# A change to a kernel

A Trainium2 kernel in Tile. Each change is traced through the code before it is run; then its result is given, and at the end why.

## The inputs

From the reference program:

~~~python
D_MODEL = 1024
BATCH = 1
SEQ = 128
DEPTH = 2
DEC_BATCH = 1
DEC_SEQ = 512
PAST_LEN = 128
GRID_W = 64
EPS = 1e-6
F32 = jnp.float32
A_HEADS = 4
A_DK = 128
A_DV = 128
A_W = A_HEADS * A_DK
CHUNK = 32
LB_FLOOR = 1e-30
NEG_BIG = -1e30
B_W = 512
B_GROUPS = 4
CONV_W = 3
C_HEADS = 8
C_NOPE = 64
C_ROPE = 32
C_V = 64
C_Q_LORA = 384
C_KV_LORA = 256
ROPE_THETA = 10000.0
Q_BLOCK = 128
D_FF = 2816
N_BRANCH = 3
IN_SIZES = (A_W, A_W, A_W, A_W, A_W, B_W, B_W, B_W, C_Q_LORA, C_KV_LORA + C_ROPE, N_BRANCH * D_MODEL)
IN_COLS = 5 * A_W + 3 * B_W + C_Q_LORA + C_KV_LORA + C_ROPE + N_BRANCH * D_MODEL
kernel_name = 'hybrid_flow_backbone_step'
_drawn_inputs = setup_inputs
def setup_inputs(seed: int = 0) -> dict:
    key = jax.random.key(seed)
    ks = jax.random.split(key, 32)
    def nrm(k, shape, scale):
        return jax.random.normal(k, shape, F32) * scale
    def gain(k, shape):
        return 1.0 + 0.05 * jax.random.normal(k, shape, F32)
    return {
        'x_prompt': nrm(ks[0], (BATCH, SEQ, D_MODEL), 1.0),
        'x_sample': nrm(ks[1], (DEC_BATCH, DEC_SEQ, D_MODEL), 1.0),
        'state_hgrn': nrm(ks[2], (DEC_BATCH, DEPTH, 2, A_HEADS, A_DK, A_DV), 0.5),
        'cache_mla': nrm(ks[3], (DEC_BATCH, DEPTH, PAST_LEN, C_KV_LORA + C_ROPE), 1.0),
        'c': nrm(ks[4], (DEC_BATCH, D_MODEL), 1.0),
        'c_ctx': nrm(ks[5], (D_MODEL,), 1.0),
        'w_ada': nrm(ks[6], (DEPTH, D_MODEL, 6 * D_MODEL), 0.3 * D_MODEL ** -0.5),
        'b_ada': nrm(ks[7], (DEPTH, 6 * D_MODEL), 0.01),
        'norm1': gain(ks[8], (DEPTH, D_MODEL)),
        'w_in': nrm(ks[9], (DEPTH, D_MODEL, IN_COLS), D_MODEL ** -0.5),
        'hgrn_lb_logits': nrm(ks[10], (DEPTH, 2, A_W), 0.5),
        'hgrn_gnorm': gain(ks[11], (DEPTH, A_DV)),
        'w_o_hgrn': nrm(ks[12], (DEPTH, A_W, D_MODEL), A_W ** -0.5),
        'conv_w': nrm(ks[13], (DEPTH, CONV_W, B_W), CONV_W ** -0.5),
        'w_o_conv': nrm(ks[14], (DEPTH, B_W, D_MODEL), B_W ** -0.5),
        'mla_q_norm': gain(ks[15], (DEPTH, C_Q_LORA)),
        'w_q_up': nrm(ks[16], (DEPTH, C_Q_LORA, C_HEADS * (C_NOPE + C_ROPE)), C_Q_LORA ** -0.5),
        'mla_kv_norm': gain(ks[17], (DEPTH, C_KV_LORA)),
        'w_kv_up': nrm(ks[18], (DEPTH, C_KV_LORA, C_HEADS * (C_NOPE + C_V)), C_KV_LORA ** -0.5),
        'w_o_mla': nrm(ks[19], (DEPTH, C_HEADS * C_V, D_MODEL), (C_HEADS * C_V) ** -0.5),
        'w_out': nrm(ks[20], (DEPTH, D_MODEL, D_MODEL), D_MODEL ** -0.5),
        'norm2': gain(ks[21], (DEPTH, D_MODEL)),
        'w_up': nrm(ks[22], (DEPTH, D_MODEL, 2 * D_FF), D_MODEL ** -0.5),
        'ffn_conv_w': nrm(ks[23], (DEPTH, CONV_W, 2 * D_FF), CONV_W ** -0.5),
        'w_down': nrm(ks[24], (DEPTH, D_FF, D_MODEL), D_FF ** -0.5),
        'final_norm': gain(ks[25], (D_MODEL,)),
    }
def setup_inputs(seed=0):
    import zlib
    import numpy as np
    out = dict(_drawn_inputs(seed))
    spreads = {}
    factors = {'state_hgrn': 8.0,
     'cache_mla': 8.0,
     'b_ada': 2.829,
     'hgrn_gnorm': 8.0,
     'mla_q_norm': 8.0,
     'w_q_up': 3.192,
     'norm2': 4.452}
    for name, (base, spread) in spreads.items():
        noise = np.random.default_rng([zlib.crc32(name.encode()), seed]).standard_normal(out[name].shape)
        drawn = base * np.exp(spread * noise) if base else spread * noise
        out[name] = __import__('jax').numpy.asarray(drawn.astype(out[name].dtype))
    for name, factor in factors.items():
        out[name] = (out[name] * factor).astype(out[name].dtype)
    return out
~~~

## The kernel

This version passes the check below. Parts that the changes do not touch are left out, as marked.

~~~python
from contextlib import ExitStack
import concourse.bass as bass
import concourse.tile as tile
from concourse import mybir
from concourse._compat import with_exitstack
F32 = mybir.dt.float32
R32 = mybir.dt.float32r
I32 = mybir.dt.int32
U8 = mybir.dt.uint8
AF = mybir.ActivationFunctionType
ALU = mybir.AluOpType
AX = mybir.AxisListType
P = 128
DEPTH = 2
TC, TS = 128, 512
T = TC + TS
TK = T + P
NCH = T // P
D = 1024
KD = D // P
HA = 4
HC = 8
FF = 2816
NFF = FF // P
EPS = 1e-6
HALF = T // 2
SEGS = (((0, TC, 0), (TC, HALF, 1)), ((HALF, T, 1),))
ALLSEGS = ((0, TC, 0), (TC, T, 1))
LO = 512 - HALF
LEVELS = (1, 2, 4, 8, 16, 32, 64)
# ... lines 31 to 35 left out
NG = 70 + 2 * NFF
@with_exitstack
def hybrid_flow_kernel(ctx: ExitStack, tc: tile.TileContext, a: dict):
    nc = tc.nc
    V, S, G, PE = nc.vector, nc.scalar, nc.gpsimd, nc.tensor
    const = ctx.enter_context(tc.tile_pool(name="const", bufs=1))
    wp = ctx.enter_context(tc.tile_pool(name="wp", bufs=4))
    mp = ctx.enter_context(tc.tile_pool(name="mp", bufs=8))
    small = ctx.enter_context(tc.tile_pool(name="small", bufs=4))
    def cload(name, shape, src, dt=F32):
        t = const.tile(list(shape), dt, name=name)
        nc.sync.dma_start(t, src)
        return t
    def pool_of(name, **kw):
        return tc.tile_pool(name=name, bufs=1, reuse_waits="tile", **kw)
    def psum_of(name):
        return pool_of(name, space=bass.MemoryType.PSUM)
    def tmp_t(name):
        return mp.tile([P, T], F32, tag="xa", name=name, bufs=8)
    def strided(t, off, dims):
        b = t[:]
        return bass.AP(b.tensor, b.offset + off, (tuple(b.ap[0]),) + tuple(dims))
    def half(j):
        return slice(j * HALF, (j + 1) * HALF)
# ... lines 60 to 68 stand in the diff
        else:
            pool, n = keep
            hi = pool.tile([P, cols], R32, tag=f"khi{cols}", name="khi", bufs=n)
            lo = pool.tile([P, cols], R32, tag=f"klo{cols}", name="klo", bufs=n)
        split(raw[:, :cols], hi[:, :cols], lo[:, :cols])
        return hi, lo
    def weights(srcs, keep=None):
        W = []
        for src in srcs:
            n = src.shape[-1] // P
            wh, wl = load_w(src, n * P, keep)
            W += [(wh[:, i * P:(i + 1) * P], wl[:, i * P:(i + 1) * P]) for i in range(n)]
# ... lines 81 to 83 left out
    def product(o, W, X, j):
        n = len(W)
        for k, ((wh, wl), (xh, xl)) in enumerate(zip(W, X, strict=True)):
            PE.matmul(o, wh, xh[:, half(j)], start=(k == 0), stop=False)
            PE.matmul(o, wh, xl[:, half(j)], start=False, stop=False)
            PE.matmul(o, wl, xh[:, half(j)], start=False, stop=(k == n - 1))
    def linear(srcs, X, evict):
        W = weights(srcs)
        for j in range(2):
            o = ps.lin()
# ... lines 94 to 111 stand in the diff
        V.tensor_scalar(out.bitcast(I32), sh, -1, 0x5F3759DF, ALU.mult, ALU.add)
        t = small.tile([P, n], F32, tag="rs_t", name="rs_t")
        for _ in range(3):
            V.tensor_tensor(t, out, out, ALU.mult)
            V.scalar_tensor_tensor(t, t, -0.5, m, ALU.mult, ALU.mult)
            V.scalar_tensor_tensor(out, t, 1.5, out, ALU.add, ALU.mult)
    def rstd_bc(sqs, n, tmp, t0, t1):
        starts = [min(c, t1 - P) for c in range(t0, t1, P)]
        nw = len(starts)
        sums = ps.one()
        for c, s0 in enumerate(starts):
            for i, s in enumerate(sqs):
                PE.matmul(sums[:, 2 * c:2 * c + 2], s[:, s0:s0 + P], ones[:, 0:2],
                          start=(i == 0), stop=(i == len(sqs) - 1))
        m = small.tile([P, NCH], F32, tag="rs_m", name="rs_m")
        V.tensor_scalar(m[:, :nw], sums[:, 0:2 * nw:2], 1.0 / n, EPS, ALU.mult, ALU.add)
        r = small.tile([P, NCH], F32, tag="rs_r", name="rs_r")
        rsqrt_small(r[:, :nw], m[:, :nw], nw)
# ... lines 130 to 213 stand in the diff
    def run(steps, n=None):
        for _ in steps:
            if n is not None:
                n -= 1
                if n <= 0:
                    return
    def ada_scale(l, which):
        sc = modT[l][:, 8 + 24 * which:16 + 24 * which, :]
        V.scalar_tensor_tensor(amul[l][:, which], sc, 1.0,
                               norms[:, l, which].unsqueeze(2).to_broadcast([P, KD, 2]), ALU.add, ALU.mult)
    class Squares:
# ... lines 225 to 228 left out
        def add(self, i, j):
            c = half(j)
            n = self.count[j]
            self.count[j] += 1
            if n < 2:
                S.activation(self.acc[n][:, c], x[i][:, c], AF.Square)
            else:
                s = self.pool.tile([P, HALF], F32, tag="sq", name="sq", bufs=2)
                S.activation(s, x[i][:, c], AF.Square)
                (G if n < KD - 2 else V).tensor_tensor(self.acc[n % 2][:, c], self.acc[n % 2][:, c], s, ALU.add)
        def rstd(self, j):
            dg = self.pool.tile([P, 3 * P], F32, tag="dg", name="dg", bufs=1)
            return rstd_bc(self.acc, D, dg, j * HALF, (j + 1) * HALF)
# ... lines 242 to 248 stand in the diff
            xh, xl = X[i]
            on_pool = i % 2 == 1
            for s0, s1, s in SEGS[j]:
                b0, b1 = s0 - j * HALF, s1 - j * HALF
                sh = modT[l][:, 24 * which + i, s:s + 1]
                V.scalar_tensor_tensor(t[:, b0:b1], x[i][:, s0:s1], amul[l][:, which, i, s:s + 1],
                                       bc[:, b0:b1], ALU.mult, ALU.mult)
                if on_pool:
                    S.activation(t[:, b0:b1], t[:, b0:b1], AF.Identity, bias=sh)
                else:
                    S.activation(xh[:, s0:s1], t[:, b0:b1], AF.Identity, bias=sh)
                    V.scalar_tensor_tensor(xl[:, s0:s1], t[:, b0:b1], sh, xh[:, s0:s1].bitcast(F32),
                                           ALU.add, ALU.subtract)
            if on_pool:
# ... lines 263 to 276 stand in the diff
        F = t640("F", 1, (P, 2, T))
        QK = t640("QK", 2, (P, 4, T))
        vT = t640("vT")
        gs = t640("gs", 2)
        def sig(o, scale=1.0):
            s = hp.tile([P, HALF], F32, tag="sg", name="sg", bufs=3)
            S.activation(s, o, AF.Sigmoid, scale=scale)
            return s
        def query(o, j, c):
            V.scalar_tensor_tensor(q[:, c], o, QSCALE, sig(o), ALU.mult, ALU.mult)
        def forget(d):
            i = d * HA + h
            def ev(o, j, c):
                s1, s2 = sig(o), sig(o, -1.0)
                S.activation(F[:, d, c], s1, AF.Identity, scale=om[:, l, i:i + 1], bias=lbm[:, l, i:i + 1])
                S.activation(QK[:, 2 + d, c], s2, AF.Identity, scale=om[:, l, i:i + 1], bias=lbd[:, l, i:i + 1])
            return ev
        def gate(o, j, c):
            V.scalar_tensor_tensor(gs[:, c], o, gnorm[:, l:l + 1], sig(o), ALU.mult, ALU.mult)
# ... lines 296 to 301 stand in the diff
    def hgrn_scan(l, h, proj, hp, st, y):
        def t640(tag, bufs=1):
            return hp.tile([P, T], F32, tag=tag, name=tag, bufs=bufs)
        q, F, QK, vT, gs = proj
        ksum = t640("kc", 2)
        G.tensor_tensor(ksum, QK[:, 2], QK[:, 3], ALU.add)
        A = t640("A")
        A3 = A.rearrange("p (c t) -> p c t", c=NCH)
        def put(level, o):
            V.copy_predicated(A3, masks[:, level].unsqueeze(1).to_broadcast([P, NCH, P]),
                              o[:, 0:T].rearrange("p (c t) -> p c t", c=NCH))
        Tot = F
        for li, hh in enumerate(LEVELS):
            nb = P // (2 * hh)
            kc = t640("kc", 2)
            S.copy(kc.rearrange("p (b two h) -> p b two h", two=2, h=hh),
                   strided(QK, 2 * T, ((2 * hh, nb * NCH), (T + hh, 2), (1, hh))))
            o = ps.two("sc")
            for c in range(NCH):
                PE.matmul(o[:, c * P:(c + 1) * P], kc[:, c * P:(c + 1) * P],
# ... lines 322 to 325 left out
            V.tensor_tensor(up, up, strided(Tot, 0, ((n, 2), (2, nblk), (0, hh))), ALU.mult)
            dn = strided(QK, 0, dims)
            V.tensor_tensor(dn, dn, strided(Tot, n + 1, ((-n, 2), (2, nblk), (0, hh))), ALU.mult)
            T2 = hp.tile([P, 2, nblk], F32, tag=f"T{hh}", name=f"T{hh}", bufs=1)
            V.tensor_tensor(T2, Tot[:, :, 0:n:2], Tot[:, :, 1:n:2], ALU.mult)
            Tot = T2
            if li == 0:
                S.copy(A, o[:, 0:T])
                o = ps.two("sc")
                for c in range(NCH):
                    PE.matmul(o[:, c * P:(c + 1) * P], ksum[:, c * P:(c + 1) * P], q[:, c * P:(c + 1) * P],
                              start=True, stop=True)
# ... lines 338 to 344 stand in the diff
        S.copy(Vt, o[:, 0:T])
        Sd = [[None] * NCH for _ in range(2)]
        for d in range(2):
            chunks = (0, 1, 2, 3) if d == 0 else (0, 4, 3, 2)
            pt = ps.one()
            for i, c in enumerate(chunks):
                PE.transpose(pt[:, i * P:(i + 1) * P], QK[:, 2 + d, c * P:(c + 1) * P], ident)
            kt = hp.tile([P, 4, P], F32, tag="kc", name="kt", bufs=2)
            S.copy(kt, pt.rearrange("p (c t) -> p c t", c=4))
            pu = ps.one()
            for i, c in enumerate(chunks):
                PE.matmul(pu[:, i * P:(i + 1) * P], kt[:, i], Vt[:, c * P:(c + 1) * P], start=True, stop=True)
            ns = hp.tile([P, 4, P], F32, tag=f"S{d}", name=f"S{d}", bufs=1)
            S.copy(ns[:, 0], pu[:, 0:P])
            nc.sync.dma_start(a["new_state"][l, d, h], ns[:, 0])
            prev = st[:, d * HA + h]
            for i, c in enumerate(chunks):
# ... lines 362 to 364 left out
                V.scalar_tensor_tensor(ns[:, i], prev, Tot[:, d, c:c + 1], pu[:, i * P:(i + 1) * P],
                                       ALU.mult, ALU.add)
                prev = ns[:, i]
            Sd[d][4 if d == 0 else 1] = prev
        po = ps.two("sc")
        for c in range(NCH):
            o = po[:, c * P:(c + 1) * P]
            cc = slice(c * P, (c + 1) * P)
            PE.matmul(o, Vt[:, cc], A[:, cc], start=True, stop=(c == 0))
            if c > 0:
                PE.matmul(o, Sd[0][c], QK[:, 1, cc], start=False, stop=False)
                PE.matmul(o, Sd[1][c], QK[:, 0, cc], start=False, stop=True)
        o = po[:, 0:T]
        sq = t640("kc", 2)
        S.activation(sq, o, AF.Square)
        V.tensor_tensor(y, o, gs, ALU.mult)
        bc = rstd_bc([sq], P, t640("og"), 0, T)
        V.tensor_tensor(y, y, bc, ALU.mult)
    PADW = T + 3
    def conv_tile(l, i, X, cp, ch, y):
        hs = tmp_t("hs")
        linear(w_main(l, G_CONV + 3 * i), X, lambda o, j, c: S.copy(hs[:, c], o))
        def mul_h(o, j, c):
            for s0, s1, s in SEGS[j]:
                V.tensor_tensor(ch[:, 1 + s + s0:1 + s + s1], o[:, s0 - j * HALF:s1 - j * HALF],
                                hs[:, s0:s1], ALU.mult)
        linear(w_main(l, G_CONV + 3 * i + 1), X, mul_h)
        n = PADW - 2
        u = y
        V.tensor_scalar(u, ch[:, 0:n], conv_w[:, l, 0, i:i + 1], None, ALU.mult)
        V.scalar_tensor_tensor(u, ch[:, 1:1 + n], conv_w[:, l, 1, i:i + 1], u, ALU.mult, ALU.add)
        V.scalar_tensor_tensor(u, ch[:, 2:2 + n], conv_w[:, l, 2, i:i + 1], u, ALU.mult, ALU.add)
        def mul_b(o, j, c):
            for s0, s1, s in SEGS[j]:
                V.tensor_tensor(y[:, s + s0:s + s1], o[:, s0 - j * HALF:s1 - j * HALF], y[:, s + s0:s + s1],
                                ALU.mult)
        linear(w_main(l, G_CONV + 3 * i + 2), X, mul_b)
    def merge(l, br, m, X, Y, h_acc, pool, first):
        th = pool.tile([P, T], F32, tag="th", name="th", bufs=2)
        linear(w_main(l, G_GATE + br * KD + m), X,
               lambda o, j, c: S.activation(th[:, c], o, AF.Tanh, scale=0.5))
        if first:
            h_acc[m] = tmp_t("h")
        dst = h_acc[m] if first else th
        linear([a["w_o"][l, br, m]], Y,
               lambda o, j, c: V.scalar_tensor_tensor(dst[:, c], th[:, c], 1.0, o, ALU.add, ALU.mult))
        if not first:
            (V if br == 0 and m >= KD - 2 else G).tensor_tensor(h_acc[m], h_acc[m], th, ALU.add)
    def mla_setup(l, X, kp):
# ... lines 414 to 420 left out
        cc = tmp_t("cc")[:, 0:2 * P].rearrange("p (k t) -> p k t", k=2)
# ... lines 422 to 424 left out
        ck = [tmp_t("ck") for _ in range(2)]
        cq = [tmp_t("cq") for _ in range(3)]
        sk, sq = tmp_t("sk"), tmp_t("sq")
# ... lines 428 to 438 left out
        for g, t, s, first in todo[:3]:
# ... lines 440 to 443 left out
        for (g, t, s, first), W in zip(todo[:3], Ws):
# ... lines 445 to 447 left out
        for g, t, s, first in todo[3:]:
            linear(w_main(l, g), X, lambda o, j, c: ev(o, j, c, t, s, first))
        t1 = tmp_t("t1")
        def rope_keys(o, j, c):
            for s0, s1, s in SEGS[j]:
                src = o[:, s0 - j * HALF:s1 - j * HALF]
# ... lines 454 to 463 left out
        bc = rstd_bc([sk], 256, dg, 0, T)
# ... lines 465 to 468 left out
        bc = rstd_bc([sq], 384, dg, 0, T)
# ... lines 470 to 488 left out
    def mla_values(l, hf, kv, kp):
        wh, wl = load_w(a["w_v"][l, hf], 512)
        Vh = kp.tile([P, TK // P, 4, P], R32, tag="Vh", name="Vh")
        for c0 in range(0, TK // P, 2):
# ... lines 493 to 499 left out
            for c in (c0, c0 + 1):
                for par in range(2):
                    src = o[:, (c - c0) * 256:(c - c0 + 1) * 256].rearrange(
# ... lines 503 to 507 left out
    def mla_keys(l, pair, kv, KT):
        wh, wl = load_w(a["w_k"][l, pair], 256)
# ... lines 510 to 520 left out
    def mla_query(l, hd, CQ, rope, kp):
# ... lines 522 to 527 left out
        def ev(o, j, c):
            S.mul(q[:, c], o, ASCALE)
            s0, s1, _ = SEGS[j][-1]
            V.scalar_tensor_tensor(t2[r:r + 32, s0:s1], o[r + 32:r + 64, s0 - j * HALF:s1 - j * HALF], ASCALE,
                                   sinT[r + 32:r + 64, s0 - TC:s1 - TC], ALU.mult, ALU.mult)
        linear([a["w_q"][l, hd]], CQ, ev)
        V.tensor_tensor(q[r:r + 32, TC:T], q[r:r + 32, TC:T], cosT[r:r + 32], ALU.mult)
        V.tensor_tensor(q[r:r + 32, TC:T], q[r:r + 32, TC:T], t2[r:r + 32, TC:T], ALU.add)
        split(q, qh, ql)
        return qh, ql
    def softmax_block(par, Q, KTp, tq, k0, nk):
# ... lines 539 to 541 left out
        o = ps.two("sc")
        hk = nk // 2 if nk > 512 else nk
        for qq, kk, st, sp in ((qh, kh, True, False), (qh, kl, False, False), (ql, kh, False, True)):
            for j in range(nk // hk):
                PE.matmul(o[:, 512 - hk + j * hk:512 + j * hk], qq[rows, tq * P:(tq + 1) * P],
                          kk[rows, k0 + j * hk:k0 + (j + 1) * hk], start=st, stop=sp)
        s = o[:, 512 - hk:512 - hk + nk]
        nmx = small.tile([P, 1], F32, tag="nmx", name="nmx")
        V.tensor_reduce(nmx, s, axis=AX.X, op=ALU.max, negate=True)
        p = tmp_t("p")
        den = small.tile([P, 1], F32, tag="den", name="den")
        S.activation(p[:, 0:nk], s, AF.Exp, bias=nmx, accum_out=den)
        V.reciprocal(den, den)
        S.mul(p[:, 0:nk], p[:, 0:nk], den)
        return p
    def transpose_block(p, nk, pth, ptl, qcol):
        o = ps.two("pt")
        n = nk // P
        for i in range(n):
            PE.transpose(o[:, i * P:(i + 1) * P], p[:, i * P:(i + 1) * P], ident)
        split(o[:, 0:nk].rearrange("p (c t) -> p c t", c=n),
              pth[:, 0:n, qcol:qcol + P], ptl[:, 0:n, qcol:qcol + P])
    def weigh_values(hd, Vh, pth, ptl, nq, kc0, nkc, y, t0, kp):
        par = hd % 2
        po = ps.one()
        for i in range(nkc):
            for x_, st, sp in ((pth, i == 0, False), (ptl, False, i == nkc - 1)):
                PE.matmul(po[:, 0:nq], Vh[:, kc0 + i, hd % 4], x_[:, i, 0:nq], start=st, stop=sp)
        a0, b0 = (0, 64) if par == 0 else (64, 0)
        tmp = kp.tile([P, HALF], F32, tag="pvt", name="pvt")
        S.copy(tmp[a0:a0 + 64, 0:nq], po[b0:b0 + 64, 0:nq])
        V.tensor_tensor(y[a0:a0 + 64, t0:t0 + nq], po[a0:a0 + 64, 0:nq], tmp[a0:a0 + 64, 0:nq], ALU.add)
    def mla_pair(pair, Qs, KT, Vh, kp, y):
# ... lines 575 to 583 left out
        for par in range(2):
            for i in range(NCH):
# ... lines 586 to 589 left out
                if pend is not None:
                    finish(pend)
                pend = (2 * pair + par, i, p, pts)
        finish(pend)
    def up_half(W, X, o, j):
        product(o[:, LO + j * HALF:LO + (j + 1) * HALF], W, X, j)
    def ffn_conv(l, g, o, fp):
        o = o[:, LO:LO + T]
        u = fp.tile([P, T], F32, tag="u", name="u", bufs=4)
        S.mul(u, o, fconv[:, l, 1, g:g + 1])
        for s0, s1, s in ALLSEGS:
            V.scalar_tensor_tensor(u[:, s0 + 1:s1], o[:, s0:s1 - 1], fconv[:, l, 0, g:g + 1], u[:, s0 + 1:s1],
                                   ALU.mult, ALU.add)
            V.scalar_tensor_tensor(u[:, s0:s1 - 1], o[:, s0 + 1:s1], fconv[:, l, 2, g:g + 1], u[:, s0:s1 - 1],
                                   ALU.mult, ALU.add)
        return u
    def ffn_act(ua, ub, fp):
        S.activation(ua, ua, AF.Silu)
        V.tensor_tensor(ua, ua, ub, ALU.mult)
        fh = fp.tile([P, T], R32, tag="fh", name="fh", bufs=7)
# ... lines 610 to 629 stand in the diff
            for i in range(KD):
                nc.scalar.dma_start(a["x_keep"][i], x[i])
        with pool_of("yp") as yp:
            yB = [yp.tile([P, T + 1], F32, tag="yB", name="yB", bufs=4) for _ in range(4)]
            yC = [yp.tile([P, T], F32, tag="yC", name="yC", bufs=4) for _ in range(4)]
            with pool_of("cp") as cp, pool_of("kp") as kp:
                pad = cp.tile([P, PADW], F32, name="pad")
                for c in (0, TC + 1, PADW - 1):
                    G.memset(pad[:, c:c + 1], 0.0)
                CQ, kv, KT, rope = mla_setup(l, X, kp)
                for pair in range(4):
                    if pair % 2 == 0:
                        Vh = mla_values(l, pair // 2, kv, kp)
                    mla_keys(l, pair, kv, KT)
# ... lines 644 to 655 stand in the diff
            with pool_of("zp") as zp:
                def split_y(br, y):
                    Y = []
                    for t in y:
                        yh = zp.tile([P, T], R32, tag="yh", name="yh", bufs=4)
                        yl = zp.tile([P, T], R32, tag="yl", name="yl", bufs=4)
                        for s0, s1, s in ALLSEGS:
                            off = s if br == 1 else 0
# ... lines 664 to 682 stand in the diff
                            next(todo)
                    for _ in todo:
                        pass
# ... lines 686 to 698 stand in the diff
            for j in range(2):
                for m in both_ways(j):
                    if j == 0:
                        W[m] = weights(w_main(l, G_OUT + m), (wo, 2 * KEEP) if m < KEEP else None)
                        nc.scalar.dma_start(new_x(m), a["xT"][m] if l == 0 else a["x_keep"][m])
                    o = ps.lin()
# ... lines 705 to 722 stand in the diff
                groups = [(s * NFF + j, 2 * j + s) for j in range(k0, k1) for s in range(2)]
                us = []
                def done(g, o):
                    us.append(ffn_conv(l, g, o, fp))
                    if len(us) == 2:
                        Y.append(ffn_act(us[0], us[1], fp))
                        us.clear()
                lead = 3 if pi == 0 else 0
                held = []
                for g, wg in groups[:lead]:
                    W = weights(w_main(l, G_UP + wg))
                    o = ps.two("f")
                    up_half(W, X, o, 0)
                    held.append((g, W, o))
                for g, W, o in held:
                    up_half(W, X, o, 1)
                    done(g, o)
                for i, (g, wg) in enumerate(groups[lead:]):
                    W = weights(w_main(l, G_UP + wg))
                    o = ps.two("f")
                    for j in range(2):
                        up_half(W, X, o, j)
                    done(g, o)
                    run(steps, 2)
                if l == 0 and last:
                    run(steps)
                    ada_scale(1, 0)
                    ada_scale(1, 1)
                W = {}
                for j in range(2):
                    for m in both_ways(j) if last else range(KD):
                        if j == 0:
                            srcs = [a["w_down"][l, m][:, k * P:min(k + 4, k1) * P] for k in range(k0, k1, 4)]
                            W[m] = weights(srcs, (fp, KEEP) if last and m < KEEP else None)
                        f = ps.two("f")
                        run(steps, 1)
                        for jj in ((j,) if last else (0, 1)):
                            o = f[:, 512 * jj:512 * jj + HALF]
                            product(o, W[m], Y, jj)
# ... lines 762 to 784 stand in the diff
    f = np.float32
    g = {k: np.asarray(v) for k, v in inp.items()}
    x = np.concatenate([g["x_prompt"][0], g["x_sample"][0]], axis=0)
    out = {"xT": x.T.reshape(KD, P, T)}
    def cols(w, kt):
        n = w.shape[1] // P
        return w.reshape(kt, P, n, P).transpose(2, 1, 0, 3).reshape(n, P, kt * P)
    swap = np.concatenate([np.arange(8, 16), np.arange(0, 8), np.arange(24, 32), np.arange(16, 24)])
    rope = np.arange(32)
    mains, wos, wqs, wks, wvs, wds, adas = [], [], [], [], [], [], []
    for l in range(DEPTH):
        wi = g["w_in"][l]
        ix = []
        for h in range(HA):
            for s in range(5):
                ix.append(np.arange(P) + s * 512 + h * P)
        for i in range(4):
            for s in (7, 6, 5):
                ix.append(np.arange(P) + s * 512 + i * P)
        ix.append(np.arange(384) + 4096)
        ix.append(np.arange(256) + 4480)
        kr = np.concatenate([rope, swap]) + 4736
        ix += [kr, kr]
        ix.append(np.arange(3072) + 4768)
        up = []
        for j in range(NFF):
            up += [np.arange(P) + j * P, np.arange(P) + FF + j * P]
        main = np.concatenate([wi[:, np.concatenate(ix)], g["w_out"][l], g["w_up"][l][:, np.concatenate(up)]], axis=1)
        main = cols(main, KD)
        mains.append(main.reshape(NG, P, 2, 512).transpose(0, 2, 1, 3))
        wos.append(np.stack([cols(g[k][l], 4) for k in ("w_o_hgrn", "w_o_conv", "w_o_mla")]))
# ... lines 816 to 820 left out
        wqs.append(cols(g["w_q_up"][l][:, np.concatenate(qi)], 3))
        kv = g["w_kv_up"][l].reshape(256, HC, P)
        wks.append(cols(kv[:, :, :64].reshape(256, 512), 2))
        v = kv[:, :, 64:].reshape(2, P, 2, 256)
        wvs.append(v.transpose(2, 1, 0, 3).reshape(2, P, 512))
        wds.append(cols(g["w_down"][l], NFF))
        ad = g["w_ada"][l].reshape(KD, P, 12, 512)
        adas.append(ad.transpose(2, 0, 1, 3))
    out.update(w_main=np.stack(mains), w_o=np.stack(wos), w_q=np.stack(wqs), w_k=np.stack(wks), w_v=np.stack(wvs),
               w_down=np.stack(wds), w_ada=np.stack(adas))
    st = g["state_hgrn"][0]
    out["state"] = st.transpose(0, 3, 1, 2, 4).reshape(DEPTH, P, 8, P)
    ca = g["cache_mla"][0]
    out["cache_c"] = ca[:, :, :256].reshape(DEPTH, P, 2, P).transpose(0, 3, 2, 1)
    cr = ca[:, :, 256:].transpose(0, 2, 1)
    out["cache_r"] = np.concatenate([cr, cr, cr, cr], axis=1)
    out["cT"] = np.stack([g["c_ctx"], g["c"][0]], axis=1).reshape(KD, P, 2).transpose(1, 0, 2)
    out["b_ada"] = g["b_ada"].reshape(DEPTH, 48, P).transpose(2, 0, 1)
    out["norms"] = np.stack([g["norm1"], g["norm2"]], axis=1).reshape(DEPTH, 2, KD, P).transpose(3, 0, 1, 2)
    out["fnorm"] = g["final_norm"].reshape(KD, P).T
    out["lbl"] = g["hgrn_lb_logits"].reshape(DEPTH, 8, P).transpose(2, 0, 1)
    out["gnorm"] = g["hgrn_gnorm"].T
    out["conv_w"] = g["conv_w"].reshape(DEPTH, 3, 4, P).transpose(3, 0, 1, 2)
    out["qn_w"] = g["mla_q_norm"].reshape(DEPTH, 3, P).transpose(2, 0, 1)
    out["kn_w"] = g["mla_kv_norm"].reshape(DEPTH, 2, P).transpose(2, 0, 1)
    out["fconv"] = g["ffn_conv_w"].reshape(DEPTH, 3, 2 * NFF, P).transpose(3, 0, 1, 2)
    out["ident"] = np.eye(P, dtype=f)
    out["sel"] = np.array([[1, 0], [0, 1], [1, 0], [0, 1]], f)
# ... lines 849 to 859 left out
    out["masks"] = np.stack([(xor >= h) & (xor < 2 * h) for h in LEVELS] + [xor == 0], axis=1).astype(f)
    return {k: np.ascontiguousarray(v) for k, v in out.items()}
_OUTS = {
    "yT": (KD, P, T),
    "new_state": (DEPTH, 2, HA, P, P),
# ... lines 865 to 890 left out
~~~

## The check

Each version is built for the chip and then run in the instruction-level simulator with its race detector on. The run must end, and the outputs must be finite and agree with the reference within bounds. A version can fail by a data race, a semaphore race, a deadlock, NaN or inf, wrong values, a read of memory that it has not written, or a refusal by the build. The simulator fills memory that was never written with NaN and refuses most reads of bytes that still belong to an earlier tile. Tile gives a tile its slot at its first write; tiles of one tag take their slots in the order in which the code first writes them, while other ready work may be reordered; a deadlock over slots is found when the kernel is built.

## Change 1, to the kernel above

~~~diff
--- before.py
+++ after.py
@@ -60,9 +60,10 @@
     def split(x, hi, lo, hi_on=None):
         (hi_on or S.copy)(hi, x)
         V.tensor_tensor(lo, x, hi.bitcast(F32), ALU.subtract)
-    def load_w(src, cols, keep=None):
-        raw = wp.tile([P, 512], F32, tag="wraw", name="wraw", bufs=4)
-        nc.sync.dma_start(raw[:, :cols], src)
+    def load_w(src, cols, keep=None, raw=None):
+        if raw is None:
+            raw = wp.tile([P, 512], F32, tag="wraw", name="wraw", bufs=4)
+            nc.sync.dma_start(raw[:, :cols], src)
         if keep is None:
             hi = wp.tile([P, 512], R32, tag="whi", name="whi", bufs=WB)
             lo = wp.tile([P, 512], R32, tag="wlo", name="wlo", bufs=WB)
@@ -94,18 +95,37 @@
             product(o, W, X, j)
             evict(o, j, half(j))
     class ps:
-        pool = None
+        lp = ctx.enter_context(tc.tile_pool(name="lp", bufs=2, space=bass.MemoryType.PSUM))
+        big = None
+        cm = None
+        BUFS = {"mla": {"sc": 2, "pt": 1}, "hgrn": {"sc": 2, "m": 1, "ad": 1}, "ffn": {"f": 3}}
+        @staticmethod
+        def phase(name):
+            if ps.cm is not None:
+                ps.cm.__exit__(None, None, None)
+            ps.name = name
+            if name is not None:
+                ps.cm = psum_of("big")
+                ps.big = ps.cm.__enter__()
+        @staticmethod
+        def bank():
+            return ps.lp.tile([P, 512], F32, tag="lin", name="lin")
         @staticmethod
         def lin():
-            return ps.pool.tile([P, 512], F32, tag="lin", name="lin", bufs=2)[:, 0:HALF]
+            return ps.bank()[:, 0:HALF]
         @staticmethod
         def two(tag):
-            return ps.pool.tile([P, 1024], F32, tag=tag, name=tag, bufs={"sc": 2, "pt": 1, "f": 3}[tag])
+            return ps.big.tile([P, 1024], F32, tag=tag, name=tag, bufs=ps.BUFS[ps.name][tag])
         @staticmethod
-        def one():
-            if ps.ffn:
-                return ps.pool.tile([P, 512], F32, tag="m", name="m", bufs=2)
-            return ps.two("pt")[:, 0:512]
+        def one(tag="m"):
+            if ps.name == "ffn":
+                return ps.bank()
+            if ps.name == "mla":
+                return ps.two("pt")[:, 0:512]
+            return ps.big.tile([P, 512], F32, tag=tag, name=tag, bufs=1)
+        @staticmethod
+        def wide():
+            return ps.two("pt" if ps.name == "mla" else "sc")
     def rsqrt_small(out, m, n):
         sh = small.tile([P, n], I32, tag="rs_i", name="rs_i")
         V.tensor_scalar(sh, m.bitcast(I32), 1, None, ALU.logical_shift_right)
@@ -130,84 +150,42 @@
         V.tensor_tensor(tmp[:, 0:nw * P].rearrange("p (c t) -> p c t", c=nw),
                         ident.unsqueeze(1).to_broadcast([P, nw, P]),
                         r[:, :nw].unsqueeze(2).to_broadcast([P, nw, P]), ALU.mult)
-        bc = ps.one() if t1 - t0 <= 512 else ps.two("pt")
+        bc = ps.one() if t1 - t0 <= 512 else ps.wide()
         for c, s0 in enumerate(starts):
             PE.matmul(bc[:, s0 - t0:s0 - t0 + P], ones, tmp[:, c * P:(c + 1) * P], start=True, stop=True)
         return bc[:, 0:t1 - t0]
     cT = cload("cT", [P, KD, 2], a["cT"])
-    ident = cload("ident", [P, P], a["ident"])
+    sel = cload("sel", [4, 2], a["sel"])
     ones = const.tile([P, P], F32, name="ones")
     G.memset(ones, 1.0)
-    sel = cload("sel", [4, 2], a["sel"])
     x = [None] * KD
     def new_x(i):
         x[i] = tmp_t("x")
         return x[i]
-    for i in range(KD):
-        nc.scalar.dma_start(new_x(i), a["xT"][i])
     cs = const.tile([P, KD, 2], F32, name="cs")
     S.activation(cs, cT, AF.Sigmoid)
     V.tensor_tensor(cs, cs, cT, ALU.mult)
     c4 = const.tile([P, KD, 4], R32, name="c4")
     split(cs, c4[:, :, 0:2], c4[:, :, 2:4], hi_on=V.tensor_copy)
-    b_ada = cload("b_ada", [P, DEPTH, 48], a["b_ada"])
-    norms = cload("norms", [P, DEPTH, 2, KD], a["norms"])
-    fnorm = cload("fnorm", [P, KD], a["fnorm"])
-    lbl = cload("lbl", [P, DEPTH, 8], a["lbl"])
-    gnorm = cload("gnorm", [P, DEPTH], a["gnorm"])
-    conv_w = cload("conv_w", [P, DEPTH, 3, 4], a["conv_w"])
-    qn_w = cload("qn_w", [P, DEPTH, 3], a["qn_w"])
-    kn_w = cload("kn_w", [P, DEPTH, 2], a["kn_w"])
-    fconv = cload("fconv", [P, DEPTH, 3, 2 * NFF], a["fconv"])
-    masks = const.tile([P, len(LEVELS) + 1, P], U8, name="masks")
-    for i in (0, 4):
-        mf = mp.tile([P, 4, P], F32, tag="Xh", name="mf")
-        nc.sync.dma_start(mf, a["masks"][:, i:i + 4])
-        V.tensor_copy(masks[:, i:i + 4], mf)
-    lbm = const.tile([P, DEPTH, 8], F32, name="lbm")
-    om = const.tile([P, DEPTH, 8], F32, name="om")
-    lbd = const.tile([P, DEPTH, 8], F32, name="lbd")
-    mx = small.tile([P, 8], F32, tag="lb0", name="mx")
-    V.tensor_tensor(mx, lbl[:, 0], lbl[:, 1], ALU.max)
-    e = small.tile([P, DEPTH, 8], F32, tag="lb1", name="e")
-    for l in range(DEPTH):
-        V.tensor_tensor(e[:, l], lbl[:, l], mx, ALU.subtract)
-    S.activation(e, e, AF.Exp)
-    den = small.tile([P, 8], F32, tag="lb0", name="den")
-    V.tensor_tensor(den, e[:, 0], e[:, 1], ALU.add)
-    V.reciprocal(den, den)
-    pr = small.tile([P, DEPTH, 8], F32, tag="lb1", name="pr")
-    for l in range(DEPTH):
-        V.tensor_tensor(pr[:, l], e[:, l], den, ALU.mult)
-    lb = small.tile([P, DEPTH, 8], F32, tag="lb1", name="lb")
-    V.tensor_tensor(lb[:, 0], pr[:, 0], pr[:, 0], ALU.subtract)
-    V.tensor_tensor(lb[:, 1], pr[:, 0], pr[:, 1], ALU.add)
-    V.tensor_tensor(lb[:, 1], lb[:, 1], pr[:, 0], ALU.subtract)
-    V.tensor_scalar(lbm, lb, 1e-30, None, ALU.max)
-    V.tensor_scalar(om, lb, -1.0, 1.0, ALU.mult, ALU.add)
-    V.tensor_tensor(lbd, lb, lbm, ALU.subtract)
     modT = [const.tile([P, 48, 2], F32, name=f"mod{l}") for l in range(DEPTH)]
     amul = [const.tile([P, 2, KD, 2], F32, name=f"amul{l}") for l in range(DEPTH)]
-    def ada_steps(l, groups, psum, parts, spare):
-        n = 4 if parts else 2
+    def ada_steps(l, groups, psum, spare, whole=None):
         for g in groups:
             o = psum()
+            if whole is not None:
+                big = whole.tile([P, KD, 512], F32, tag="ada", name="ada", bufs=4)
+                nc.sync.dma_start(big, a["w_ada"][l, g].rearrange("k p c -> p k c"))
             for k in range(KD):
-                if parts:
-                    wh, wl = load_w(a["w_ada"][l, g, k], 512)
-                    PE.matmul(o[0:4, :], c4[:, k, :], wh, start=(k == 0), stop=False)
-                    PE.matmul(o[0:4, :], c4[:, k, :], wl, start=False, stop=(k == KD - 1))
-                else:
-                    raw = wp.tile([P, 512], F32, tag="wraw", name="wraw", bufs=4)
-                    nc.sync.dma_start(raw, a["w_ada"][l, g, k])
-                    PE.matmul(o[0:2, :], cs[:, k, :], raw, start=(k == 0), stop=(k == KD - 1))
+                wh, wl = load_w(a["w_ada"][l, g, k], 512, raw=None if whole is None else big[:, k])
+                PE.matmul(o[0:4, :], c4[:, k, :], wh, start=(k == 0), stop=False)
+                PE.matmul(o[0:4, :], c4[:, k, :], wl, start=False, stop=(k == KD - 1))
                 if k < KD - 1:
                     yield
             m4 = spare()
-            S.copy(m4[0:n], o[0:n, :])
+            S.copy(m4[0:4], o[0:4, :])
             p2 = ps.one()
             for j in range(4):
-                PE.matmul(p2[:, 2 * j:2 * j + 2], m4[0:n, j * P:(j + 1) * P], sel[0:n], start=True, stop=True)
+                PE.matmul(p2[:, 2 * j:2 * j + 2], m4[0:4, j * P:(j + 1) * P], sel, start=True, stop=True)
             V.tensor_tensor(modT[l][:, 4 * g:4 * g + 4, :], p2[:, 0:8].rearrange("p (j s) -> p j s", s=2),
                             b_ada[:, l, 4 * g:4 * g + 4].unsqueeze(2).to_broadcast([P, 4, 2]), ALU.add)
             yield
@@ -242,7 +220,7 @@
     def new_X():
         return [(mp.tile([P, T], R32, tag="Xh", name="Xh"), mp.tile([P, T], R32, tag="Xl", name="Xl"))
                 for _ in range(KD)]
-    def mod_norm(l, which, sq, j, X):
+    def norm_steps(l, which, sq, j, X):
         bc = sq.rstd(j)
         for i in range(KD):
             t = sq.pool.tile([P, HALF], F32, tag="nt", name="nt", bufs=3)
@@ -263,14 +241,22 @@
                 c = half(j)
                 S.copy(xh[:, c], t)
                 G.tensor_tensor(xl[:, c], t, xh[:, c].bitcast(F32), ALU.subtract)
+            yield
     KEEP = KD - 3
     def both_ways(j):
         return list(range(KD)) if j == 0 else list(range(KD - 1, KEEP - 1, -1)) + list(range(KEEP))
+    def out_steps(sq, j):
+        bc = sq.rstd(j)
+        for i in range(KD):
+            t = sq.pool.tile([P, HALF], F32, tag="nt", name="nt", bufs=3)
+            V.scalar_tensor_tensor(t, x[i][:, half(j)], fnorm[:, i:i + 1], bc, ALU.mult, ALU.mult)
+            nc.sync.dma_start(a["yT"][i, :, half(j)], t)
+            yield
     def add_gated(l, m, gate, o, j):
         for s0, s1, s in SEGS[j]:
             V.scalar_tensor_tensor(x[m][:, s0:s1], o[:, s0 - j * HALF:s1 - j * HALF],
                                    modT[l][:, gate + m, s:s + 1], x[m][:, s0:s1], ALU.mult, ALU.add)
-    def hgrn_project(l, h, X, hp):
+    def hgrn_project(l, h, X, hp, steps):
         def t640(tag, bufs=1, shape=(P, T)):
             return hp.tile(list(shape), F32, tag=tag, name=tag, bufs=bufs)
         q = t640("q")
@@ -296,6 +282,7 @@
         evs = (query, forget(0), forget(1), lambda o, j, c: S.copy(vT[:, c], o), gate)
         for i, ev in enumerate(evs):
             linear(w_main(l, G_HG + 5 * h + i), X, ev)
+            run(steps, 1)
             if i in (1, 2):
                 V.tensor_tensor(QK[:, 2 - i], q, F[:, i - 1], ALU.mult)
         return q, F, QK, vT, gs
@@ -338,7 +325,7 @@
                 put(len(LEVELS), o)
             else:
                 put(li, o)
-        o = ps.two("pt")
+        o = ps.wide()
         for c in range(NCH):
             PE.transpose(o[:, c * P:(c + 1) * P], vT[:, c * P:(c + 1) * P], ident)
         Vt = t640("Vt")
@@ -610,20 +597,60 @@
         fl = fp.tile([P, T], R32, tag="fl", name="fl", bufs=7)
         split(ua, fh, fl)
         return fh, fl
-    ps.ffn = False
-    pp = psum_of("pm0")
-    ps.pool = pp.__enter__()
-    run(ada_steps(0, range(4), lambda: ps.two("sc")[:, 0:512], False,
-                  lambda: mp.tile([P, 512], F32, tag="Xh", name="m4")))
-    ada_scale(0, 0)
+    ident = cload("ident", [P, P], a["ident"])
+    b_ada = cload("b_ada", [P, DEPTH, 48], a["b_ada"])
+    norms = cload("norms", [P, DEPTH, 2, KD], a["norms"])
+    ps.phase("mla")
     npool = pool_of("np0")
     sq = Squares(npool.__enter__())
+    with pool_of("ap") as ap:
+        start = ada_steps(0, range(4), lambda: ps.two("sc")[:, 0:512],
+                          lambda: mp.tile([P, 512], F32, tag="Xh", name="m4"), ap)
+        run(start, 2 * KD)
+        for i in range(KD):
+            nc.scalar.dma_start(new_x(i), a["xT"][i])
+        run(start)
+        ada_scale(0, 0)
+    fnorm = cload("fnorm", [P, KD], a["fnorm"])
+    lbl = cload("lbl", [P, DEPTH, 8], a["lbl"])
+    gnorm = cload("gnorm", [P, DEPTH], a["gnorm"])
+    conv_w = cload("conv_w", [P, DEPTH, 3, 4], a["conv_w"])
+    qn_w = cload("qn_w", [P, DEPTH, 3], a["qn_w"])
+    kn_w = cload("kn_w", [P, DEPTH, 2], a["kn_w"])
+    fconv = cload("fconv", [P, DEPTH, 3, 2 * NFF], a["fconv"])
+    masks = const.tile([P, len(LEVELS) + 1, P], U8, name="masks")
+    for i in (0, 4):
+        mf = mp.tile([P, 4, P], F32, tag="Xh", name="mf")
+        nc.sync.dma_start(mf, a["masks"][:, i:i + 4])
+        V.tensor_copy(masks[:, i:i + 4], mf)
     for j in range(2):
         for i in range(KD):
             sq.add(i, j)
     X = new_X()
     for j in range(2):
-        mod_norm(0, 0, sq, j, X)
+        run(norm_steps(0, 0, sq, j, X))
+    lbm = const.tile([P, DEPTH, 8], F32, name="lbm")
+    om = const.tile([P, DEPTH, 8], F32, name="om")
+    lbd = const.tile([P, DEPTH, 8], F32, name="lbd")
+    mx = small.tile([P, 8], F32, tag="lb0", name="mx")
+    V.tensor_tensor(mx, lbl[:, 0], lbl[:, 1], ALU.max)
+    e = small.tile([P, DEPTH, 8], F32, tag="lb1", name="e")
+    for l in range(DEPTH):
+        V.tensor_tensor(e[:, l], lbl[:, l], mx, ALU.subtract)
+    S.activation(e, e, AF.Exp)
+    den = small.tile([P, 8], F32, tag="lb0", name="den")
+    V.tensor_tensor(den, e[:, 0], e[:, 1], ALU.add)
+    V.reciprocal(den, den)
+    pr = small.tile([P, DEPTH, 8], F32, tag="lb1", name="pr")
+    for l in range(DEPTH):
+        V.tensor_tensor(pr[:, l], e[:, l], den, ALU.mult)
+    lb = small.tile([P, DEPTH, 8], F32, tag="lb1", name="lb")
+    V.tensor_tensor(lb[:, 0], pr[:, 0], pr[:, 0], ALU.subtract)
+    V.tensor_tensor(lb[:, 1], pr[:, 0], pr[:, 1], ALU.add)
+    V.tensor_tensor(lb[:, 1], lb[:, 1], pr[:, 0], ALU.subtract)
+    V.tensor_scalar(lbm, lb, 1e-30, None, ALU.max)
+    V.tensor_scalar(om, lb, -1.0, 1.0, ALU.mult, ALU.add)
+    V.tensor_tensor(lbd, lb, lbm, ALU.subtract)
     for l in range(DEPTH):
         npool.__exit__(None, None, None)
         if l > 0:
@@ -644,12 +671,7 @@
                     Qs = [mla_query(l, 2 * pair + par, CQ, rope, kp) for par in range(2)]
                     mla_pair(pair, Qs, KT, Vh, kp, yC[pair])
                     conv_tile(l, pair, X, cp, pad, yB[pair])
-                    if l == 0:
-                        run(ada_steps(0, (4 + 2 * pair, 5 + 2 * pair),
-                                      lambda: ps.pool.tile([P, 512], F32, tag="lin", name="lin", bufs=2), False,
-                                      lambda: tmp_t("m4")[:, 0:512]))
-            if l == 0:
-                ada_scale(0, 1)
+            ps.phase("hgrn")
             yA = [None] * 4
             h_acc = [None] * KD
             H = [None] * KD
@@ -664,19 +686,23 @@
                             split(t[:, s0 + off:s1 + off], yh[:, s0:s1], yl[:, s0:s1])
                         Y.append((yh, yl))
                     return Y
+                steps = ada_steps(0, range(4, 12), lambda: ps.one("ad"),
+                                  lambda: cur[-1].tile([P, T], F32, tag="th", name="m4", bufs=2)[:, 0:512]) if l == 0 else iter(())
                 def early_merges(pool):
                     for br, y, first in ((2, yC, True), (1, yB, False)):
                         Y = split_y(br, y)
                         for m in range(KD):
                             merge(l, br, m, X, Y, h_acc, pool, first)
+                            run(steps, 2)
                             yield
                 with pool_of("hp") as hp:
+                    cur = [hp]
                     st = hp.tile([P, 8, P], F32, name="st")
                     nc.sync.dma_start(st, a["state"][l])
                     todo = early_merges(hp)
                     next(todo)
                     for h in range(HA):
-                        proj = hgrn_project(l, h, X, hp)
+                        proj = hgrn_project(l, h, X, hp, steps)
                         yA[h] = yp.tile([P, T], F32, tag="yC", name="yA", bufs=4)
                         hgrn_scan(l, h, proj, hp, st, yA[h])
                         for _ in range((2, 4, 4, 5)[h]):
@@ -686,13 +712,18 @@
                 hq = pool_of("hq", side="right")
                 hq_ = hq.__enter__()
                 with pool_of("tp") as tp:
+                    cur.append(tp)
                     Y = split_y(0, yA)
                     for m in range(KD):
                         merge(l, 0, m, X, Y, h_acc, tp, False)
+                        run(steps, 2)
                         H[m] = [hq_.tile([P, T], R32, tag=t, name=t, bufs=KD) for t in ("Hh", "Hl")]
                         hh, hl = H[m]
                         S.mul(hh, h_acc[m], 0.5)
                         V.scalar_tensor_tensor(hl, h_acc[m], 0.5, hh.bitcast(F32), ALU.mult, ALU.subtract)
+                    if l == 0:
+                        run(steps)
+                        ada_scale(0, 1)
         with pool_of("np2") as pool, pool_of("wo") as wo:
             sq = Squares(pool)
             W = {}
@@ -705,18 +736,19 @@
                     product(o, W[m], H, j)
                     add_gated(l, m, 16, o, j)
                     sq.add(m, j)
+                    if j == 1:
+                        run(first, 1)
                 if j == 0:
                     X = new_X()
-                mod_norm(l, 1, sq, j, X)
+                    first = norm_steps(l, 1, sq, 0, X)
+            run(first)
+            run(norm_steps(l, 1, sq, 1, X))
         hq.__exit__(None, None, None)
-        pp.__exit__(None, None, None)
-        pp = psum_of(f"pf{l}")
-        ps.pool = pp.__enter__()
-        ps.ffn = True
+        ps.phase("ffn")
         npool = pool_of("np0")
         sq = Squares(npool.__enter__())
         with pool_of("fp") as fp:
-            steps = ada_steps(1, range(12), ps.one, True, lambda: fp.tile([P, 512], F32, tag="m4", name="m4")) if l == 0 else iter(())
+            steps = ada_steps(1, range(12), ps.one, lambda: fp.tile([P, 512], F32, tag="m4", name="m4")) if l == 0 else iter(())
             for pi, (k0, k1) in enumerate(FFPARTS):
                 last = pi == len(FFPARTS) - 1
                 Y = []
@@ -762,23 +794,19 @@
                             add_gated(l, m, 40, o, jj)
                             if last:
                                 sq.add(m, jj)
+                                if jj == 1:
+                                    run(first, 1)
                     if not last:
                         break
-                    if l + 1 < DEPTH:
-                        if j == 0:
+                    if j == 0:
+                        if l + 1 < DEPTH:
                             X = new_X()
-                        mod_norm(l + 1, 0, sq, j, X)
-                    else:
-                        bc = sq.rstd(j)
-                        for i in range(KD):
-                            t = sq.pool.tile([P, HALF], F32, tag="nt", name="nt", bufs=3)
-                            V.scalar_tensor_tensor(t, x[i][:, half(j)], fnorm[:, i:i + 1], bc, ALU.mult, ALU.mult)
-                            nc.sync.dma_start(a["yT"][i, :, half(j)], t)
-        pp.__exit__(None, None, None)
-        if l + 1 < DEPTH:
-            pp = psum_of(f"pm{l + 1}")
-            ps.pool = pp.__enter__()
-            ps.ffn = False
+                            first = norm_steps(l + 1, 0, sq, 0, X)
+                        else:
+                            first = out_steps(sq, 0)
+            run(first)
+            run(norm_steps(l + 1, 0, sq, 1, X) if l + 1 < DEPTH else out_steps(sq, 1))
+        ps.phase("mla" if l + 1 < DEPTH else None)
     npool.__exit__(None, None, None)
 def _host_layout(inp):
     import numpy as np
~~~

### Trace

1. Hunks in order.
- `load_w`: optional `raw`, which skips the "wraw" tile and its DMA.
- `ps`: a permanent PSUM pool `lp` (tag "lin", 2 slots) and a per-phase pool "big"; new `phase`, `bank`, `wide`, `one(tag)`.
- `rstd_bc`: the wide `bc` comes from `ps.wide()`.
- Prologue: constant loads, `x` loads and the `lb` arithmetic move later.
- `ada_steps`: always the hi/lo path; optional `whole` pool, tag "ada", [P, 8, 512] fp32, 4 slots.
- `mod_norm` becomes the generator `norm_steps`; `out_steps` is new.
- `hgrn_project`: `run(steps, 1)` after each `linear`. `hgrn_scan`: `ps.wide()`.
- Main body: phase "mla", pool "ap", `run(start, 2 * KD)`, then the `x` loads.
- The ada groups 4 to 11 move to phase "hgrn", with PSUM tag "ad" and `m4` on tag "th".
- Out projection and FFN: `first` is interleaved with the j == 1 loop.

2. PSUM banks. "lin" takes 2. Phase mla adds sc 2×2 + pt 2 = 6, hgrn adds sc 4 + m 1 + ad 1 = 6, ffn adds f 3×2 = 6. Each phase totals 8, the count per partition in the Trainium skill page "PSUM — Partial Sum Buffer". It fits.

3. Pool nesting in `phase`. "big" is exited while `yp` or `np0` is open. The old code did `pp.__exit__` with `npool` open, entered after `pp`, only at the end of the layer. Those are SBUF pools, while "big" sits above `lp` in PSUM and is closed before the next "big" opens. The PSUM order is a clean stack.

4. Pool "ap" is 4 × 16 KiB = 64 KiB per partition, alive beside const, wp, mp (3 tags × 8 × 2560 B = 60 KiB) and np0. `yp`, `kp` and `hp` are not open yet. `WB` is left out, so no total can be formed. `hp` already held "th" through `merge`, so no growth there. `big[:, k]` is [P, 512] fp32 in SBUF, read by ScalarE and VectorE in `split`; the DMA moves 2 KiB runs.

5. Moved names. `b_ada` and `ident` are assigned before `run(start, ...)`, `norms` before `ada_scale(0, 0)`, and `lbm`, `masks` before the layer loop. `cur` is set before the first `run(steps, 2)` inside `next(todo)`. `modT[0]` column 16 + m lies in groups 4 and 5, and columns 24 to 47 in groups 6 to 11. All are written by `run(steps)` in `tp` before `add_gated(l, m, 16, ...)`. The first norm reads columns 0 to 15, groups 0 to 3. Every read has its writer ahead of it.

6. Steps in phase hgrn. The generator yields 8 times a group, 64 in all. Early merges give 16 × 2 = 32, projections 4 × 5 = 20, so 52 steps run under `hp`. The rest run under `tp`, where `cur[-1]` is `tp`. `m4` is taken and consumed inside one step. The open accumulator "ad" has its own bank, so no other `start=True` clears its bits. While the steps run, `p2` uses "m", whose other tiles (`pt`, `pu`, `sums`) are consumed inside `hgrn_scan`, with no step between. `m4` and `th` share 2 slots; each `run` follows a completed `merge` or `linear`, so neither can block the other for good.

7. `ps.wide()` in `hgrn_scan`. The `vT` transposes take an "sc" slot after earlier `o` tiles were read by `put`. At the end `po` holds one slot and `bc` takes the other, whose last tile was read by `S.copy(Vt, ...)`. `sums` is on "m". Two slots suffice.

8. Out projection, phase hgrn. `first` starts at j == 1, m = 7: `sums` and then `bc` on "m" (1 slot). `sums` is read into `m` before `bc` is written. `o` uses "lin", so `bc` can stay alive over 8 steps. `xh` writes wait on the old X, whose last readers are the merges, all earlier. Half 0 of `acc` and `x` is complete and j == 1 writes only half 1. No cycle here.

9. FFN, phase ffn: `ps.one()` is now `ps.bank()`, 2 slots of "lin", as "m" had 2 before. For the ada steps `o` and `p2` alternate, and they end before the down projection of the last part. In the last part `sums` and `bc` take both slots and `f` uses its own tag. `bc` lives through the 8 steps with no other "lin" request. For j == 1 of the norm, `sums` takes the old `sums` slot and `bc` waits for the earlier readers of the first `bc`.

10. Does the ada accumulator survive across non-last parts? `run(steps, 1)` in the down loop and `run(steps, 2)` keep one group open on one slot, with `p2` on the other. Group g: `o` slot A, `p2` slot B; the next `o` gets A after `S.copy(m4...)`. Nothing else asks for "lin" there, since `up_half` uses `product` on "f".

11. Weight slots under interleaving. In the j == 1 loop, `W[7]`, `W[6]`, `W[5]` are unkept "whi" tiles, used first. `norm_steps` loads no weights, so it asks for no "whi" slot. In the last FFN part `run(steps, 1)` meets an exhausted generator. In phase hgrn, ada steps load weights only between complete `linear` calls. In non-last parts, `run(steps, 1)` comes between `weights(...)` and `product`, adding one "whi" tile beside `W[m]`; the old call there also used the hi/lo path, so the demand on `WB` is unchanged.

12. Tag "xa", 8 slots. In the prologue the 8 `x` tiles fill them, and `m4` uses "Xh". The removed `tmp_t("m4")` lowers demand. In phase hgrn `h_acc` holds up to 8 and the ada steps take none.

13. Generators across pool exits. `first` in the out projection finishes inside `np2`. In the FFN, `run(first)` and the second norm sit inside `with fp` and before `ps.phase`; their `bc` is on `lp`, which never closes. `first` at `jj == 1` is guarded by `last`, and j == 0 has defined it by then. It makes 8 calls for 8 yields, and `run(first)` only ends it. `first` also names a loop variable in `early_merges`, local to that function.

14. `X = new_X()` in the last part: the old X is read by `up_half` only, all before the down loop. `out_steps` stores half 0 of `x[i]` after every `add_gated` for j == 0, and both halves of `yT` are written.

15. `run(start, 2 * KD)`: `for _ in steps` with `return` leaves the generator suspended, since `start` holds it. Sixteen steps cover groups 0 and 1, and `run(start)` finishes 2 and 3 inside "ap". With `c4` holding hi in rows 0:2 and lo in 2:4, `sel` sums rows 0+2 and 1+3, which is the right product.

16. Weighing. No fault follows from the printed lines. The riskiest new access is the single-slot tag "m" in phase hgrn, where `bc` lives across the j == 1 loop; it is closed by `o = ps.lin()` drawing on `lp` and not on "m". The open risk is SBUF room for "ap", which cannot be summed. The forecast is a pass.

Verdict before the run: it passes the check (chance of passing: 66 in 100).

### Result

The version passed the check.

## Why change 1 passed

A near version deadlocked:

~~~text
DeadlockException: Deadlock detected!
Tile mf_578 (needed by I-579, InstDMACopy from kernel.py::630) is waiting for a slot of tag 'Xh' of pool 'mp' (bufs=8); all of that tag's slots are held by Xh_397, Xh_399, Xh_401, Xh_403, Xh_405, Xh_407, Xh_409, Xh_411.
Tile yh_6397 (needed by I-6399, InstTensorCopy from kernel.py::61) is waiting for a slot of tag 'yh' (without tag= or offset=, a tile's tag is its name) of pool 'zp' (bufs=4); all of that tag's slots are held by yh_3650, yh_3656, yh_3662, yh_3668.
[cut]
~~~

From that version to this one:

~~~diff
--- before.py
+++ after.py
@@ -612,10 +612,4 @@
         run(start)
         ada_scale(0, 0)
-    for j in range(2):
-        for i in range(KD):
-            sq.add(i, j)
-    X = new_X()
-    for j in range(2):
-        run(norm_steps(0, 0, sq, j, X))
     fnorm = cload("fnorm", [P, KD], a["fnorm"])
     lbl = cload("lbl", [P, DEPTH, 8], a["lbl"])
@@ -630,4 +624,10 @@
         nc.sync.dma_start(mf, a["masks"][:, i:i + 4])
         V.tensor_copy(masks[:, i:i + 4], mf)
+    for j in range(2):
+        for i in range(KD):
+            sq.add(i, j)
+    X = new_X()
+    for j in range(2):
+        run(norm_steps(0, 0, sq, j, X))
     lbm = const.tile([P, DEPTH, 8], F32, name="lbm")
     om = const.tile([P, DEPTH, 8], F32, name="om")
~~~

The weakest place is tag "Xh" of pool `mp`, 8 slots. `new_X()` takes all 8, and the mask staging tile shares the tag: `mf = mp.tile([P, 4, P], F32, tag="Xh", name="mf")`. In the passing version both `mf` loads and `V.tensor_copy(masks[:, i:i + 4], mf)` stand before `X = new_X()`, so `mf` releases its slots with no dependence on X.

The deciding rule is the check's: a tile gets its slot at its first write, and tiles of one tag are first written in code order. The slot count comes from the code and the message.

The near version ran `new_X()` and `norm_steps` first. The message shows `mf_578` waiting on eight holders, `Xh_397` to `Xh_411`, the `Xh` tiles of that first X: in the printed code only `new_X()` names tiles `Xh`, and the diff puts its first call ahead of the `mf` load at line 630, the line the message names. X is last read in `merge(l, 0, m, X, Y, h_acc, tp, False)`. Its `Y` comes from `yA`, which `hgrn_scan` builds through `put`, and `put` reads `masks`, which needs `mf`. Each later `merge` takes its "lin" tile for the product with X after the previous `merge`'s product with `Y`, in code order, so that closes the cycle. The `yh_6397` wait is likely a consequence; the message is cut and does not say.

Tile found that deadlock while building, so no program resulted. The passing version on a chip: not run.

The trace in hindsight. The forecast was right, but the deciding order was never checked. Step 5 noted `masks` "before the layer loop", which also held in the deadlocked version. Step 12 saw "Xh" only for `m4`. No step counted `mf` against the 8 tiles of `new_X()`, and step 16 ranked tag "m" riskiest.

Step 5 is false in "All are written by `run(steps)` in `tp`": 52 of the 64 steps run under `hp`, and six `run(steps, 2)` calls in `tp` take the other 12, so `run(steps)` finds none left.

Step 15 misnames an axis: `c4` holds hi and lo in columns 0:2 and 2:4 of its last axis, which become rows of `o`; the sum it describes is right. Steps 4 and 11 rested on the left-out `WB`; step 3 guessed at the builder. The pass settles the room for "ap", the pool nesting and the "whi" slots.

To carry over. When a change moves a staging load, look up its tag and count the live tiles of that tag at the new position. If long-lived tiles already fill the slots, check whether their last reader depends on the staged data.
